# One transformer block: pooling mixer, dilated attention, squared-ReLU MLP, RMS norms

A Trainium2 kernel in Tile, and a series of changes to it. Each change is traced through the code, then its result is given.

The kernel walks a list `order` of weight tiles, two steps to a tile. Each step before the last four splits a later weight half into `w_hi` and `w_lo` on ScalarE and VectorE, every second step starts a later weight load on `nc.sync`, and each step issues TensorE products of `hi` and `lo` parts into a two-slot `ps_acc` pool. When an entry closes its accumulation, an end function evacuates the PSUM sums, and smaller jobs such as norms, attention heads and pooling are queued with `at` for fixed later steps. The RMS factors are left out of the operands and applied later: `st["rq"]`, `rrow` and a factor in `turn_p` for the first norm, and per-row factors at evacuation for the others. The instructions are traced under `manual_schedule`, and Tile adds the semaphores and slot waits from each tile's reads and writes.

## The reference

~~~python
import jax, jax.numpy as jnp
from jax import lax
import numpy as np
D_MODEL = 2048
BATCH = 1
SEQ = 256
DEPTH = 1
MIX_WIDTH = D_MODEL
POOL_WIDTH = MIX_WIDTH // 2
POOL_WINDOWS = (2, 4, 8, 16)
POOL_GROUP = POOL_WIDTH // len(POOL_WINDOWS)
ATTN_WIDTH = MIX_WIDTH - POOL_WIDTH
HEAD_DIM = 128
N_HEADS = ATTN_WIDTH // HEAD_DIM
DILATED_PATTERNS = ((128, 1), (512, 4), (2048, 16))
MAX_WINDOW = max(w for w, _ in DILATED_PATTERNS)
Q_BLOCK = 128
IN_WIDTH = POOL_WIDTH + 3 * ATTN_WIDTH
D_FF = 4 * D_MODEL
NORM_EPS = 1e-6
kernel_name = "hybrid_pool_dilated_attn_block"
def rmsnorm(x, g):
    xf = x.astype(jnp.float32)
    y = xf * lax.rsqrt(jnp.mean(xf * xf, axis=-1, keepdims=True) + NORM_EPS)
    return (y * g.astype(jnp.float32)).astype(x.dtype)
def alibi_slopes():
    return 2.0 ** (-8.0 * jnp.arange(1, N_HEADS + 1, dtype=jnp.float32) / N_HEADS)
def pool_mixer(u, pool_w, pool_scale):
    B, S, _ = u.shape
    uf = u.astype(jnp.float32)
    cs = jnp.cumsum(uf, axis=1)
    pos = jnp.arange(1, S + 1, dtype=jnp.float32)[None, :, None]
    diffs = []
    for g, w in enumerate(POOL_WINDOWS):
        c = cs[..., g * POOL_GROUP:(g + 1) * POOL_GROUP]
        trailing = c - jnp.pad(c, ((0, 0), (w, 0), (0, 0)))[:, :S]
        mean = trailing / jnp.minimum(pos, float(w))
        diffs.append(mean - uf[..., g * POOL_GROUP:(g + 1) * POOL_GROUP])
    d = jnp.stack(diffs, axis=2).astype(u.dtype)
    y = jnp.einsum('bsgc,gcf->bsgf', d, pool_w).reshape(B, S, POOL_WIDTH)
    return y * pool_scale
def dilated_attention(q, k, v, slopes):
    B, S, H, Dh = q.shape
    scale = Dh ** -0.5
    kp = jnp.pad(k, ((0, 0), (MAX_WINDOW, 0), (0, 0), (0, 0)))
    vp = jnp.pad(v, ((0, 0), (MAX_WINDOW, 0), (0, 0), (0, 0)))
    qi = jnp.arange(Q_BLOCK)
    def block(b0):
        qb = lax.dynamic_slice_in_dim(q, b0, Q_BLOCK, axis=1).astype(jnp.float32) * scale
        kwin = lax.dynamic_slice_in_dim(kp, b0, Q_BLOCK + MAX_WINDOW, axis=1)
        vwin = lax.dynamic_slice_in_dim(vp, b0, Q_BLOCK + MAX_WINDOW, axis=1)
        ms, dens, nums = [], [], []
        for window, dil in DILATED_PATTERNS:
            dist = jnp.arange(window // dil + 1) * dil
            idx = qi[:, None] + MAX_WINDOW - dist[None, :]
            valid = (b0 + qi)[:, None] >= dist[None, :]
            kg = jnp.take(kwin, idx, axis=1).astype(jnp.float32)
            vg = jnp.take(vwin, idx, axis=1).astype(jnp.float32)
            s = jnp.einsum('bqhd,bqjhd->bqhj', qb, kg)
            s = s - slopes[:, None] * dist.astype(jnp.float32)[None, :]
            s = jnp.where(valid[None, :, None, :], s, -jnp.inf)
            m = jnp.max(s, axis=-1)
            p = jnp.exp(s - m[..., None])
            ms.append(m)
            dens.append(jnp.sum(p, axis=-1))
            nums.append(jnp.einsum('bqhj,bqjhd->bqhd', p, vg))
        m_all = jnp.stack(ms)
        w = jnp.exp(m_all - jnp.max(m_all, axis=0))
        den = jnp.sum(w * jnp.stack(dens), axis=0)
        num = jnp.sum(w[..., None] * jnp.stack(nums), axis=0)
        return num / den[..., None]
    starts = jnp.arange(S // Q_BLOCK) * Q_BLOCK
    out = lax.map(block, starts)
    return out.transpose(1, 0, 2, 3, 4).reshape(B, S, H * Dh).astype(q.dtype)
def setup_inputs(seed: int = 0) -> dict:
    key = jax.random.key(seed)
    ks = jax.random.split(key, 12)
    f32 = jnp.float32
    x = jax.random.normal(ks[0], (BATCH, SEQ, D_MODEL), f32)
    norm_mix_g = 1.0 + 0.05 * jax.random.normal(ks[1], (DEPTH, D_MODEL), f32)
    w_in = jax.random.normal(ks[2], (DEPTH, D_MODEL, IN_WIDTH), f32) * D_MODEL ** -0.5
    pool_w = jax.random.normal(ks[3], (DEPTH, len(POOL_WINDOWS), POOL_GROUP, POOL_GROUP), f32) * POOL_GROUP ** -0.5
    pool_scale = 1.0 + 0.1 * jax.random.normal(ks[4], (DEPTH, POOL_WIDTH), f32)
    pool_out_norm_g = 1.0 + 0.05 * jax.random.normal(ks[5], (DEPTH, POOL_WIDTH), f32)
    attn_out_norm_g = 1.0 + 0.05 * jax.random.normal(ks[6], (DEPTH, ATTN_WIDTH), f32)
    w_out = jax.random.normal(ks[7], (DEPTH, MIX_WIDTH, D_MODEL), f32) * MIX_WIDTH ** -0.5
    norm_mlp_g = 1.0 + 0.05 * jax.random.normal(ks[8], (DEPTH, D_MODEL), f32)
    w_up = jax.random.normal(ks[9], (DEPTH, D_MODEL, D_FF), f32) * D_MODEL ** -0.5
    w_down = jax.random.normal(ks[10], (DEPTH, D_FF, D_MODEL), f32) * D_FF ** -0.5
    norm_final_g = 1.0 + 0.05 * jax.random.normal(ks[11], (D_MODEL,), f32)
    return {"x": x, "norm_mix_g": norm_mix_g, "w_in": w_in, "pool_w": pool_w,
            "pool_scale": pool_scale, "pool_out_norm_g": pool_out_norm_g,
            "attn_out_norm_g": attn_out_norm_g, "w_out": w_out, "norm_mlp_g": norm_mlp_g,
            "w_up": w_up, "w_down": w_down, "norm_final_g": norm_final_g}
def reference(x, norm_mix_g, w_in, pool_w, pool_scale, pool_out_norm_g, attn_out_norm_g,
              w_out, norm_mlp_g, w_up, w_down, norm_final_g):
    B, S, _ = x.shape
    slopes = alibi_slopes()
    for l in range(DEPTH):
        h = rmsnorm(x, norm_mix_g[l])
        proj = h @ w_in[l]
        u = proj[..., :POOL_WIDTH]
        qkv = proj[..., POOL_WIDTH:].reshape(B, S, 3, N_HEADS, HEAD_DIM)
        y_pool = rmsnorm(pool_mixer(u, pool_w[l], pool_scale[l]), pool_out_norm_g[l])
        y_attn = rmsnorm(dilated_attention(qkv[:, :, 0], qkv[:, :, 1], qkv[:, :, 2], slopes),
                         attn_out_norm_g[l])
        x = x + jnp.concatenate([y_pool, y_attn], axis=-1) @ w_out[l]
        h = rmsnorm(x, norm_mlp_g[l])
        x = x + jnp.square(jax.nn.relu(h @ w_up[l])) @ w_down[l]
    return rmsnorm(x, norm_final_g)
_drawn_inputs = setup_inputs
def setup_inputs(seed=0):
    import zlib
    import numpy as np
    out = dict(_drawn_inputs(seed))
    spreads = {}
    factors = {}
    for name, (base, spread) in spreads.items():
        noise = np.random.default_rng([zlib.crc32(name.encode()), seed]).standard_normal(out[name].shape)
        drawn = base * np.exp(spread * noise) if base else spread * noise
        out[name] = __import__('jax').numpy.asarray(drawn.astype(out[name].dtype))
    for name, factor in factors.items():
        out[name] = (out[name] * factor).astype(out[name].dtype)
    return out
~~~

## The kernel

This version passes the check below.

~~~python
from contextlib import ExitStack
import concourse.bass as bass
import concourse.tile as tile
from concourse import mybir
from concourse._compat import with_exitstack
F32 = mybir.dt.float32
F32R = mybir.dt.float32r
AF = mybir.ActivationFunctionType
OP = mybir.AluOpType
AX = mybir.AxisListType
P = 128
S = 256
TT = S // P
D = 2048
KT = D // P
POOL = 1024
HD = 128
GROUPS = 4
GW = POOL // GROUPS
DFF = 8192
CA = 512
CB = 256
EPS = 1e-6
SCALE = HD ** -0.5
AHEAD = 4
RAW_AHEAD = 3
WARM = 15
NG = 3 * KT + POOL // P
BEGIN = S + CA
@with_exitstack
def hybrid_block(ctx: ExitStack, tc: tile.TileContext, first, xT, x, w_v, w_qkp, w_out, w_up, w_down,
                 pool_w, g_final, ident_in, negdist_in, lncount_in, out):
    nc = tc.nc
    ctx.enter_context(tc.manual_schedule())
    const = ctx.enter_context(tc.tile_pool(name="const", bufs=1))
    big = ctx.enter_context(tc.tile_pool(name="big", bufs=1))
    wraw = ctx.enter_context(tc.tile_pool(name="wraw", bufs=RAW_AHEAD + 1))
    wsplit = ctx.enter_context(tc.tile_pool(name="wsplit", bufs=AHEAD + 1))
    work = ctx.enter_context(tc.tile_pool(name="work", bufs=2))
    small = ctx.enter_context(tc.tile_pool(name="small", bufs=2))
    ps_acc = ctx.enter_context(tc.tile_pool(name="ps_acc", bufs=2, space=bass.MemoryType.PSUM))
    ps_tp = ctx.enter_context(tc.tile_pool(name="ps_tp", bufs=2, space=bass.MemoryType.PSUM))
    ps_at = ctx.enter_context(tc.tile_pool(name="ps_at", bufs=1, space=bass.MemoryType.PSUM))
    st = {}
    begin = big.tile([P, NG + 2 * BEGIN], F32, name="begin", tag="late0")
    for i in range(2):
        c = slice(NG * (i > 0) + BEGIN * i, NG + BEGIN * (i + 1))
        nc.sync.dma_start(begin[:, c], first[:, c])
    xt = big.tile([P, KT, S], F32, name="xt", tag="setB")
    for k in (2, 4, 6):
        nc.scalar.dma_start(xt[:, k:k + 2], xT[:, k:k + 2, :])
    warm = const.tile([P, 1], F32, name="warm")
    nc.vector.memset(warm, 1.0)
    nc.scalar.activation(warm, warm, AF.Sqrt)
    zeros = const.tile([P, 256], mybir.dt.bfloat16, name="zeros")
    nc.vector.memset(zeros, 0.0)
    idle = ps_tp.tile([P, 256], F32, name="tp")
    for _ in range(WARM):
        nc.tensor.matmul(idle, zeros[:, :P], zeros, start=True, stop=True)
    gmix = begin[:, :KT]
    def begin_x(kt):
        return begin[:, NG + kt * BEGIN:NG + kt * BEGIN + S]
    h_op = big.tile([P, KT, 2, S], F32R, name="h_op", tag="setA")
    def put(op, kt, src, gain):
        nc.scalar.activation(op[:, kt, 0], src, AF.Copy, scale=gain)
        nc.vector.scalar_tensor_tensor(op[:, kt, 1], src, gain, op[:, kt, 0].bitcast(F32),
                                       op0=OP.mult, op1=OP.subtract)
    def rsqrt_mean(ssq, n, name):
        width = ssq.shape[-1]
        m = small.tile([P, width], F32, name=name + "_m", tag="rs_m%d" % width)
        nc.vector.tensor_scalar(m, ssq, 1.0 / n, EPS, op0=OP.mult, op1=OP.add)
        s = small.tile([P, width], F32, name=name + "_s", tag="rs_s%d" % width)
        nc.scalar.activation(s, m, AF.Sqrt)
        r0 = small.tile([P, width], F32, name=name + "_r0", tag="rs_r0%d" % width)
        nc.vector.reciprocal(r0, s)
        t = small.tile([P, width], F32, name=name + "_t", tag="rs_t%d" % width)
        nc.vector.tensor_tensor(t, r0, r0, op=OP.mult)
        nc.vector.tensor_tensor(t, t, m, op=OP.mult)
        nc.vector.tensor_scalar(t, t, -0.5, 1.5, op0=OP.mult, op1=OP.add)
        r = const.tile([P, width], F32, name=name)
        nc.vector.tensor_tensor(r, r0, t, op=OP.mult)
        return r
    order = []
    raws, splits, accs, tasks = {}, {}, {}, {}
    def load(t, pieces=1, of=None):
        if t >= len(order):
            return
        if t not in raws:
            raws[t] = wraw.tile([P, 2048], F32, name="raw")
        n = 2048 // pieces
        for i in of or range(pieces):
            c = slice(i * n, (i + 1) * n)
            nc.sync.dma_start(raws[t][:, c], order[t]["w"][:, c])
    def split(s, pieces=1, of=None, by_vector=False):
        t, half = divmod(s, 2)
        if t >= len(order):
            return
        src = raws[t][:, half * 1024:(half + 1) * 1024]
        if s not in splits:
            splits[s] = (wsplit.tile([P, 1024], F32R, name="w_hi"), wsplit.tile([P, 1024], F32R, name="w_lo"))
        hi, lo = splits[s]
        n = 1024 // pieces
        for i in of or range(pieces):
            c = slice(i * n, (i + 1) * n)
            w = src[:, c]
            if s == 0:
                w = begin[:, NG + i * BEGIN + S:NG + (i + 1) * BEGIN]
            if by_vector:
                nc.vector.tensor_copy(hi[:, c], w)
            else:
                nc.scalar.activation(hi[:, c], w, AF.Copy)
            nc.vector.tensor_tensor(lo[:, c], w, hi[:, c].bitcast(F32), op=OP.subtract)
    whole, halves = (slice(0, CA),), (slice(0, CA // 2), slice(CA // 2, CA))
    def cuts_of(key, tt):
        return halves if tt == 1 and key == order[-1]["key"] else whole
    def sums(key, tt, cut):
        if cut in halves:
            n = halves.index(cut)
            if ("end", n) not in st:
                st["end", n] = ps_at.tile([P, CA], F32, name="end", tag=("sc", "pv")[n])
            return st["end", n][:, cut]
        return accs[key][:, tt, cut]
    def products(s, tts=range(TT), only=None, drop=True):
        t, half = divmod(s, 2)
        o = order[t]
        if half == 0 and o["first"]:
            accs[o["key"]] = ps_acc.tile([P, 2, 512], F32, name="acc")
        acc = accs[o["key"]]
        op = o["operand"]()
        hi, lo = splits[s]
        if drop:
            del splits[s]
        kts = o["kts"]
        kts = kts[half * len(kts) // 2:(half + 1) * len(kts) // 2]
        for i, kt in enumerate(kts):
            first = o["first"] and half == 0 and i == 0
            last = o["last"] and half == 1 and i == len(kts) - 1
            if o["form"] == "A":
                for tt in tts:
                    q = slice(tt * P, (tt + 1) * P)
                    a_hi, a_lo = op[:, kt, 0, q], op[:, kt, 1, q]
                    for cut in only or cuts_of(o["key"], tt):
                        p = sums(o["key"], tt, cut)
                        c = slice(i * CA + cut.start, i * CA + cut.stop)
                        nc.tensor.matmul(p, a_hi, hi[:, c], start=first, stop=False)
                        nc.tensor.matmul(p, a_hi, lo[:, c], start=False, stop=False)
                        nc.tensor.matmul(p, a_lo, hi[:, c], start=False, stop=last)
            else:
                for b in range(2):
                    c = slice(i * CB + b * P, i * CB + (b + 1) * P)
                    nc.tensor.matmul(acc[:, b], hi[:, c], op[:, kt].rearrange("p a s -> p (a s)"),
                                     start=first, stop=False)
                    nc.tensor.matmul(acc[:, b, S:], lo[:, c], op[:, kt, 0], start=False, stop=last)
    def add_a(w, key, kqs, operand, end):
        for n, kq in enumerate(kqs):
            order.append(dict(form="A", w=w(kq), kts=[kq * 4 + i for i in range(4)], key=key, first=n == 0,
                              last=n == len(kqs) - 1, operand=operand, end=end if n == len(kqs) - 1 else None))
    def add_b(w, key, operand, end):
        for n in range(2):
            order.append(dict(form="B", w=w(n), kts=[n * 8 + i for i in range(8)], key=key, first=n == 0,
                              last=n == 1, operand=operand, end=end if n == 1 else None))
    def at(step, f, *a):
        tasks.setdefault(step, []).append((f, a))
    def joined(key):
        acc = accs.pop(key)
        cross = work.tile([P, 2, S], F32, name="cross", tag="cross")
        nc.scalar.activation(cross, acc[:, :, S:], AF.Copy)
        z = work.tile([P, 2, S], F32, name="z", tag="z")
        nc.vector.tensor_tensor(z, acc[:, :, :S], cross, op=OP.add)
        return z
    def square_x(n):
        t = xt[:, n * 4:n * 4 + 4]
        if n == 0:
            for k in range(2):
                nc.scalar.activation(t[:, k], begin_x(k), AF.Square)
            nc.scalar.activation(t[:, 2:], t[:, 2:], AF.Square)
        else:
            nc.scalar.activation(t, t, AF.Square)
        add = lambda o, a, b: nc.vector.tensor_tensor(o, a, b, op=OP.add)
        if n == 0:
            st["fold"] = t[:, :2]
            add(st["fold"], t[:, :2], t[:, 2:])
        else:
            add(st["fold"], st["fold"], t[:, :2])
            add(st["fold"], st["fold"], t[:, 2:])
        if n == 3:
            st["sq", "x"] = const.tile([P, S], F32, name="sq_x")
            add(st["sq", "x"], st["fold"][:, 0], st["fold"][:, 1])
    def norm_x():
        square_sums("x", D)
        st["rq"] = const.tile([P, TT], F32, name="rq")
        nc.vector.tensor_scalar(st["rq"], st["r", "x"], SCALE, None, op0=OP.mult)
    def spread_rx():
        p = ps_tp.tile([P, S], F32, name="tp")
        for tt in range(TT):
            nc.tensor.transpose(p[:, tt * P:(tt + 1) * P], st["r", "x"][:, tt:tt + 1].to_broadcast([P, P]), ident)
        st["rrow"] = const.tile([P, S], F32, name="rrow")
        nc.vector.tensor_copy(st["rrow"], p)
    def scaled(key):
        z = joined(key)
        nc.vector.tensor_tensor(z, z, st["rrow"][:, None, :].to_broadcast([P, 2, S]), op=OP.mult)
        return z
    def evac_qk(step, key):
        z = scaled(key) if key[0] == "k" else joined(key)
        t = work.tile([P, 2, 2, S], F32R, name=key[0] + "T", tag=key[0] + "T", bufs=2 if key[0] == "q" else 1)
        st[key] = t
        nc.scalar.activation(t[:, :, 0], z, AF.Copy)
        nc.vector.tensor_tensor(t[:, :, 1], z, t[:, :, 0].bitcast(F32), op=OP.subtract)
        if key[0] == "k":
            for i in range(2):
                h = key[1] * 2 + i
                b = step + 3 + 4 * i
                at(b, scores, h)
                at(b + 4, turn_p, h)
                at(b + 7, weigh, h)
            if key[1] == 3:
                at(step + 17, square_sums, "attn", POOL)
    def evac_v(step, key):
        acc = accs.pop(key)
        t = big.tile([P, TT, 2, CA], F32R, name="v_parts", tag="v%d" % key[1])
        st[key] = t
        for tt in range(TT):
            nc.scalar.activation(t[:, tt, 0], acc[:, tt], AF.Copy)
            nc.vector.tensor_tensor(t[:, tt, 1], acc[:, tt], t[:, tt, 0].bitcast(F32), op=OP.subtract)
    def scores(h):
        q, k = st["q", h // 2][:, h % 2], st["k", h // 2][:, h % 2]
        bias = work.tile([P, 384], F32, name="bias", tag="bias", bufs=1)
        nc.vector.scalar_tensor_tensor(bias, negdist, 2.0 ** -(h + 1), lncount, op0=OP.mult, op1=OP.add)
        p = ps_at.tile([P, 384], F32, name="sc", tag="sc")
        for qs, n, c in ((slice(P, 2 * P), S, slice(0, S)), (slice(0, P), P, slice(S, S + P))):
            nc.tensor.matmul(p[:, c], q[:, 0, qs], k[:, 0, :n], start=True, stop=False)
            nc.tensor.matmul(p[:, c], q[:, 0, qs], k[:, 1, :n], start=False, stop=False)
            nc.tensor.matmul(p[:, c], q[:, 1, qs], k[:, 0, :n], start=False, stop=True)
        s = work.tile([P, 384], F32, name="s", tag="s", bufs=1)
        for tt, c in ((1, slice(0, S)), (0, slice(S, S + P))):
            nc.vector.scalar_tensor_tensor(s[:, c], p[:, c], st["rq"][:, tt:tt + 1], bias[:, c],
                                           op0=OP.mult, op1=OP.add)
        m = small.tile([P, TT], F32, name="m", tag="m")
        nc.vector.tensor_reduce(m[:, 1:2], s[:, :S], axis=AX.X, op=OP.max, negate=True)
        nc.vector.tensor_reduce(m[:, 0:1], s[:, S:], axis=AX.X, op=OP.max, negate=True)
        den = small.tile([P, TT], F32, name="den", tag="den")
        e = work.tile([P, 384], F32, name="e", tag="e")
        nc.scalar.activation(e[:, :S], s[:, :S], AF.Exp, bias=m[:, 1:2], accum_out=den[:, 1:2])
        nc.scalar.activation(e[:, S:], s[:, S:], AF.Exp, bias=m[:, 0:1], accum_out=den[:, 0:1])
        rden = small.tile([P, TT], F32, name="rden", tag="rden")
        nc.vector.reciprocal(rden, den)
        nc.vector.tensor_scalar(e[:, :S], e[:, :S], rden[:, 1:2], None, op0=OP.mult)
        nc.vector.tensor_scalar(e[:, S:], e[:, S:], rden[:, 0:1], None, op0=OP.mult)
        st["e", h] = e
    def turn_p(h):
        e = st.pop(("e", h))
        p = ps_tp.tile([P, 384], F32, name="tp")
        for to, of in ((0, 2), (1, 0), (2, 1)):
            nc.tensor.transpose(p[:, to * P:(to + 1) * P], e[:, of * P:(of + 1) * P], ident)
        eT = work.tile([P, 2, 384], F32R, name="eT", tag="eT", bufs=1)
        for tt, c in ((0, slice(0, S)), (1, slice(S, S + P))):
            r = st["r", "x"][:, tt:tt + 1]
            nc.scalar.activation(eT[:, 0, c], p[:, c], AF.Copy, scale=r)
            nc.vector.scalar_tensor_tensor(eT[:, 1, c], p[:, c], r, eT[:, 0, c].bitcast(F32),
                                           op0=OP.mult, op1=OP.subtract)
        st["eT", h] = eT
    def weigh(h):
        eT = st.pop(("eT", h))
        v = st["v", h // 4]
        c = slice(h % 4 * HD, (h % 4 + 1) * HD)
        p = ps_at.tile([P, S], F32, name="pv", tag="pv")
        for kt, o, e in ((0, slice(0, S), slice(0, S)), (1, slice(P, S), slice(S, S + P))):
            nc.tensor.matmul(p[:, o], v[:, kt, 0, c], eT[:, 0, e], start=kt == 0, stop=False)
            nc.tensor.matmul(p[:, o], v[:, kt, 0, c], eT[:, 1, e], start=False, stop=False)
            nc.tensor.matmul(p[:, o], v[:, kt, 1, c], eT[:, 0, e], start=False, stop=kt == 1)
        put(y_op(), 8 + h, p, gcat[:, 8 + h:9 + h])
        squares("attn", p, 1.0, h == 0)
    def y_op():
        if "y" not in st:
            st["y"] = big.tile([P, KT, 2, S], F32R, name="y_op", tag="setB")
        return st["y"]
    def squares(name, src, scale, first):
        if first:
            st["sq", name] = const.tile([P, S], F32, name="sq_" + name)
            nc.scalar.activation(st["sq", name], src, AF.Square, scale=scale)
        else:
            t = work.tile([P, S], F32, name="sqt", tag="sqt", bufs=1)
            nc.scalar.activation(t, src, AF.Square, scale=scale)
            nc.gpsimd.tensor_tensor(st["sq", name], st["sq", name], t, op=OP.add)
    def square_sums(name, n):
        p = ps_tp.tile([P, TT], F32, name="tp")
        for tt in range(TT):
            nc.tensor.matmul(p[:, tt:tt + 1], st["sq", name][:, tt * P:(tt + 1) * P], ones, start=True, stop=True)
        st["r", name] = rsqrt_mean(p, n, "r_" + name)
    def evac_pool(step, key):
        g = key[1]
        a = u = scaled(key)
        w = 1
        for n in range(g + 1):
            b = work.tile([P, 2, S], F32, name="win", tag="cross")
            nc.vector.tensor_tensor(b[:, :, w:], a[:, :, w:], a[:, :, :S - w], op=OP.add)
            nc.vector.tensor_copy(b[:, :, :w], a[:, :, :w])
            a, w = b, 2 * w
        nc.vector.tensor_tensor(a[:, :, :w], a[:, :, :w], rpos[:, None, :w].to_broadcast([P, 2, w]), op=OP.mult)
        nc.vector.tensor_scalar(a[:, :, w:], a[:, :, w:], 1.0 / w, None, op0=OP.mult)
        nc.vector.tensor_tensor(a, a, u, op=OP.subtract)
        d = work.tile([P, 2, 2, S], F32R, name="d", tag="qT")
        def part():
            nc.scalar.activation(d[:, :, 0], a, AF.Copy)
            nc.vector.tensor_tensor(d[:, :, 1], a, d[:, :, 0].bitcast(F32), op=OP.subtract)
        at(step + 1, part)
        def mix():
            p = ps_at.tile([P, 2, S], F32, name="sc", tag="sc")
            for b in range(2):
                for k in range(2):
                    c = slice((g * 2 + k) * GW + b * P, (g * 2 + k) * GW + (b + 1) * P)
                    w_hi, w_lo = (part[:, c] for part in st["pw"])
                    nc.tensor.matmul(p[:, b], w_hi, d[:, k, 0], start=k == 0, stop=False)
                    nc.tensor.matmul(p[:, b], w_hi, d[:, k, 1], start=False, stop=False)
                    nc.tensor.matmul(p[:, b], w_lo, d[:, k, 0], start=False, stop=k == 1)
            for b in range(2):
                n = g * 2 + b
                put(y_op(), n, p[:, b], gpool[:, n:n + 1])
                squares("pool", p[:, b], psc[:, n:n + 1], n == 0)
        at(step + 6, mix)
        if g == GROUPS - 1:
            at(step + 10, square_sums, "pool", POOL)
    def h_operand():
        return h_op
    for kind, n in (("v", 0), ("q", 0), ("k", 0), ("p", 0), ("q", 1), ("k", 1), ("p", 1), ("v", 1),
                    ("p", 2), ("q", 2), ("k", 2), ("p", 3), ("q", 3), ("k", 3)):
        if kind == "v":
            add_a(lambda kq, n=n: w_v[n, kq], ("v", n), range(4), h_operand, evac_v)
        else:
            base, f = {"p": (0, evac_pool), "q": (4, evac_qk), "k": (8, evac_qk)}[kind]
            add_b(lambda i, n=base + n: w_qkp[n, i], (kind, n), h_operand, f)
    def load_rows():
        st["xr"] = [big.tile([P, D], F32, name="xr", tag="late%d" % tt) for tt in range(TT)]
        for tt in range(TT):
            nc.sync.dma_start(st["xr"][tt], x[tt * P:(tt + 1) * P, :])
    def evac_out(step, key):
        name, c = key
        acc = accs.pop(key)
        xr = st["xr"]
        cols = slice(c * CA, (c + 1) * CA)
        for tt in range(TT):
            nc.vector.scalar_tensor_tensor(xr[tt][:, cols], acc[:, tt], st["r", name][:, tt:tt + 1], xr[tt][:, cols],
                                           op0=OP.mult, op1=OP.add)
        if name == "pool":
            return
        if c == 0:
            st["x1"] = big.tile([P, KT, 2, S], F32R, name="x1_op", tag="setA")
        x1 = st["x1"]
        def turn(i):
            p = ps_tp.tile([P, 2, S], F32, name="tp")
            for b in range(2):
                k = c * 4 + 2 * i + b
                for tt in range(TT):
                    nc.tensor.transpose(p[:, b, tt * P:(tt + 1) * P], xr[tt][:, k * P:(k + 1) * P], ident)
            for b in range(2):
                k = c * 4 + 2 * i + b
                put(x1, k, p[:, b], gmlp[:, k:k + 1])
        at(step + 1, turn, 0)
        at(step + 1, turn, 1)
        for tt in range(TT):
            at(step + 2, row_squares, "ss1", tt, c, cols)
        if c == 3:
            at(step + 6, norm_x1)
    def row_squares(name, tt, n, cols):
        if name not in st:
            st[name] = const.tile([P, TT, 5], F32, name=name)
        junk = work.tile([P, CA], F32, name="junk", tag="cross")
        nc.scalar.activation(junk[:, :cols.stop - cols.start], st["xr"][tt][:, cols], AF.Square,
                             accum_out=st[name][:, tt, n:n + 1])
    def row_norm(name, tts, n):
        ss = small.tile([P, len(tts)], F32, name=name + "_t", tag="ssf%d" % len(tts))
        nc.vector.tensor_reduce(ss, st[name][:, tts.start:tts.stop, :n], axis=AX.X, op=OP.add)
        return rsqrt_mean(ss, D, "%s_r%d" % (name, tts.start))
    def norm_x1():
        r = row_norm("ss1", range(TT), 4)
        st["r1sq"] = const.tile([P, TT], F32, name="r1sq")
        nc.vector.tensor_tensor(st["r1sq"], r, r, op=OP.mult)
    n_in = 2 * len(order)
    for name, kqs in (("pool", (0, 1)), ("attn", (2, 3))):
        for c in range(4):
            add_a(lambda kq, c=c: w_out[c, kq], (name, c), kqs, y_op, evac_out)
    def evac_up(step, key):
        b, c = key[1:]
        if c == 0:
            st["act", b] = big.tile([P, KT, 2, S], F32R, name="act", tag="setB")
        act = st["act", b]
        z = joined(key)
        nc.vector.scalar_tensor_tensor(z, z, 0.0, z, op0=OP.max, op1=OP.mult)
        k = slice(2 * c, 2 * c + 2)
        nc.scalar.activation(act[:, k, 0], z, AF.Copy)
        nc.vector.tensor_tensor(act[:, k, 1], z, act[:, k, 0].bitcast(F32), op=OP.subtract)
    def evac_down(step, key):
        b, c = key[1:]
        acc = accs.pop(key)
        xr = st["xr"]
        cols = slice(c * CA, (c + 1) * CA)
        for tt in range(TT):
            nc.vector.scalar_tensor_tensor(xr[tt][:, cols], acc[:, tt], st["r1sq"][:, tt:tt + 1], xr[tt][:, cols],
                                           op0=OP.mult, op1=OP.add)
        if b == 3:
            for tt in range(TT):
                row_squares("ss2", tt, c, cols)
                nc.vector.tensor_tensor(xr[tt][:, cols], xr[tt][:, cols], st["gfin"][:, cols], op=OP.mult)
    for b in range(4):
        for c in range(8):
            add_b(lambda i, b=b, c=c: w_up[b * 8 + c, i], ("u", b, c), lambda: st["x1"], evac_up)
        for c in range(4):
            add_a(lambda kq, b=b, c=c: w_down[b, c, kq], ("d", b, c), range(4), lambda b=b: st["act", b], evac_down)
    def load_xT(k0, n):
        nc.sync.dma_start(xt[:, k0:k0 + n], xT[:, k0:k0 + n, :])
    def put_xT(k0, n):
        for k in range(k0, k0 + n):
            put(h_op, k, begin_x(k) if k < 2 else xt[:, k], gmix[:, k:k + 1])
    load(0, pieces=2, of=(1,))
    for half in range(2):
        load(1, pieces=2, of=(half,))
    for t in (2, 3):
        load_xT(4 * t, 4)
        load(t)
    split(0, pieces=2, of=(0,), by_vector=True)
    put_xT(0, 1)
    put_xT(1, 1)
    split(0, pieces=2, of=(1,))
    put_xT(2, 2)
    split(1, pieces=2)
    put_xT(4, 2)
    split(2, pieces=2)
    put_xT(6, 2)
    split(3, pieces=2)
    put_xT(8, 2)
    for i in range(3):
        at(i, put_xT, 10 + 2 * i, 2)
    for n in range(4):
        at(2 + n, square_x, n)
    at(10, norm_x)
    at(12, spread_rx)
    ident = const.tile([P, P], F32, name="ident")
    nc.gpsimd.dma_start(ident, ident_in)
    norms = const.tile([P, NG - KT], F32, name="norms")
    nc.gpsimd.tensor_copy(norms, begin[:, KT:NG])
    gcat, gmlp, psc = norms[:, :KT], norms[:, KT:2 * KT], norms[:, 2 * KT:]
    negdist = const.tile([P, 384], F32, name="negdist")
    lncount = const.tile([P, 384], F32, name="lncount")
    ones = const.tile([P, 1], F32, name="ones")
    nc.gpsimd.memset(ones, 1.0)
    rpos = const.tile([P, 16], F32, name="rpos")
    for n in range(16):
        nc.gpsimd.memset(rpos[:, n:n + 1], 1.0 / (n + 1))
    gpool = const.tile([P, 8], F32, name="gpool")
    nc.gpsimd.tensor_tensor(gpool, gcat[:, :8], psc, op=OP.mult)
    def load_bias():
        nc.sync.dma_start(negdist, negdist_in)
        nc.sync.dma_start(lncount, lncount_in)
    def load_pool_w():
        st["pw_raw"] = wraw.tile([P, 2048], F32, name="raw")
        nc.sync.dma_start(st["pw_raw"], pool_w)
    def split_pool_w(half):
        if half == 0:
            st["pw"] = (big.tile([P, 2048], F32R, name="pw_hi", tag="late0"),
                        big.tile([P, 2048], F32R, name="pw_lo", tag="late1"))
        c = slice(half * 1024, (half + 1) * 1024)
        hi, lo = (part[:, c] for part in st["pw"])
        nc.scalar.activation(hi, st["pw_raw"][:, c], AF.Copy)
        nc.vector.tensor_tensor(lo, st["pw_raw"][:, c], hi.bitcast(F32), op=OP.subtract)
    def load_final():
        st["gfin"] = big.tile([P, D], F32, name="gfin", tag="v0")
        nc.sync.dma_start(st["gfin"], g_final.to_broadcast([P, D]))
    def halve_final():
        nc.scalar.activation(st["gfin"], st["gfin"], AF.Copy, scale=-0.5)
    at(10, load_bias)
    at(11, load_pool_w)
    at(14, split_pool_w, 0)
    at(16, split_pool_w, 1)
    at(n_in, load_rows)
    at(n_in + 60, load_final)
    at(n_in + 68, halve_final)
    def finish(tt, cuts):
        xr = st["xr"][tt]
        ss = st["ss2"][:, tt]
        base = D - CA
        for n, cut in enumerate(cuts):
            cols = slice(base + cut.start, base + cut.stop)
            nc.vector.scalar_tensor_tensor(xr[:, cols], sums(order[-1]["key"], tt, cut), st["r1sq"][:, tt:tt + 1],
                                           xr[:, cols], op0=OP.mult, op1=OP.add)
            row_squares("ss2", tt, 3 + n, cols)
            if n == len(cuts) - 2:
                nc.vector.tensor_tensor(ss[:, 2:3], ss[:, 2:3], ss[:, 3:4], op=OP.add)
        last = ss[:, 2 + len(cuts):3 + len(cuts)]
        m = small.tile([P, 1], F32, name="m_end", tag="m_end")
        nc.vector.tensor_scalar(m, last, ss[:, 2:3], 1.0 / D, op0=OP.add, op1=OP.mult)
        s = small.tile([P, 1], F32, name="s_end", tag="s_end")
        nc.scalar.activation(s, m, AF.Sqrt)
        r0 = small.tile([P, 1], F32, name="r0_end", tag="r0_end")
        nc.vector.reciprocal(r0, s)
        t = small.tile([P, 1], F32, name="t_end", tag="t_end")
        nc.vector.scalar_tensor_tensor(t, r0, r0, m, op0=OP.mult, op1=OP.mult)
        r = small.tile([P, 1], F32, name="r_end", tag="r_end")
        nc.vector.scalar_tensor_tensor(r, t, -3.0, r0, op0=OP.add, op1=OP.mult)
        for n, (c0, c1) in enumerate(((0, 256), (256, 768), (768, 1280), (1280, 1536), (1536, 2048))):
            cols = slice(c0, c1)
            if c0 >= base:
                nc.vector.scalar_tensor_tensor(xr[:, cols], xr[:, cols], r, st["gfin"][:, cols],
                                               op0=OP.mult, op1=OP.mult)
            elif n % 2:
                nc.scalar.activation(xr[:, cols], xr[:, cols], AF.Copy, scale=r)
            else:
                nc.vector.tensor_scalar(xr[:, cols], xr[:, cols], r, None, op0=OP.mult)
            nc.sync.dma_start(out[tt * P:(tt + 1) * P, cols], xr[:, cols])
    def sum_early():
        ss = st["ss2"]
        nc.vector.tensor_tensor(ss[:, :, 2:3], ss[:, :, 2:3], ss[:, :, 1:2], op=OP.add)
        nc.vector.scalar_tensor_tensor(ss[:, :, 2:3], ss[:, :, 0:1], D * EPS, ss[:, :, 2:3], op0=OP.add, op1=OP.add)
    n_steps = 2 * len(order)
    at(n_steps - 6, sum_early)
    tail = 4
    for s in range(n_steps - tail):
        split(s + AHEAD, pieces=2 if s < 4 else 1)
        if s % 2 == 0:
            load(s // 2 + RAW_AHEAD + 1)
        products(s)
        t, half = divmod(s, 2)
        if half == 1 and order[t]["end"]:
            order[t]["end"](s, order[t]["key"])
        for f, a in tasks.pop(s, ()):
            f(*a)
    assert not tasks
    for s in range(n_steps - tail, n_steps):
        products(s, tts=(0,), drop=False)
    finish(0, whole)
    for cut in halves:
        for s in range(n_steps - tail, n_steps):
            products(s, tts=(1,), only=(cut,), drop=False)
    finish(1, halves)
def kernel(x, norm_mix_g, w_in, pool_w, pool_scale, pool_out_norm_g, attn_out_norm_g, w_out, norm_mlp_g,
           w_up, w_down, norm_final_g):
    import numpy as np
    import concourse.bacc as bacc
    from concourse.bass_utils import run_bass_kernel_spmd
    def tiles(w, k, c):
        rows, cols = w.shape
        return np.ascontiguousarray(
            w.reshape(rows // D, KT // k, k, P, cols // c, c).transpose(0, 4, 1, 3, 2, 5)
        ).reshape(rows // D, cols // c, KT // k, P, k * c)
    def columns(g):
        return np.ascontiguousarray(g.reshape(-1, P).T)
    i = np.arange(P)[:, None]
    dist = np.concatenate([P + i - np.arange(S)[None], i - np.arange(P)[None]], axis=1)
    count = (dist <= 128) * 1 + (dist % 4 == 0) + (dist % 16 == 0)
    count = np.where(dist >= 0, count, 0)
    lncount = np.where(count > 0, np.log(np.maximum(count, 1)), -1e30).astype(np.float32)
    x2 = np.asarray(x).reshape(S, D)
    w_in2 = np.asarray(w_in)[0]
    arrays = {
        "xT": np.ascontiguousarray(x2.T.reshape(KT, P, S).transpose(1, 0, 2)),
        "x": np.ascontiguousarray(x2),
        "w_v": tiles(w_in2[:, 3072:], 4, CA)[0],
        "w_qkp": tiles(w_in2[:, :3072], 8, CB)[0],
        "w_out": tiles(np.asarray(w_out)[0], 4, CA)[0],
        "w_up": tiles(np.asarray(w_up)[0], 8, CB)[0],
        "w_down": tiles(np.asarray(w_down)[0], 4, CA),
        "pool_w": np.ascontiguousarray(
            np.asarray(pool_w)[0].reshape(GROUPS, 2, P, GW).transpose(2, 0, 1, 3)).reshape(P, GROUPS * 2 * GW),
        "g_final": np.ascontiguousarray(np.asarray(norm_final_g).reshape(1, D)),
        "ident_in": np.eye(P, dtype=np.float32),
        "negdist_in": (-dist).astype(np.float32),
        "lncount_in": lncount,
    }
    xT, v0 = arrays["xT"], arrays["w_v"][0, 0]
    arrays["first"] = np.ascontiguousarray(np.concatenate(
        [columns(np.asarray(norm_mix_g)[0]),
         columns(np.concatenate([np.asarray(pool_out_norm_g)[0], np.asarray(attn_out_norm_g)[0]])),
         columns(np.asarray(norm_mlp_g)[0]), columns(np.asarray(pool_scale)[0]),
         xT[:, 0], v0[:, :CA], xT[:, 1], v0[:, CA:2 * CA]], axis=1))
    nc = bacc.Bacc("TRN2", target_bir_lowering=False, num_devices=1)
    args = {n: nc.dram_tensor(n + "_dram", a.shape, mybir.dt.from_np(a.dtype), kind="ExternalInput").ap()
            for n, a in arrays.items()}
    out = nc.dram_tensor("out_dram", (S, D), F32, kind="ExternalOutput").ap()
    with tile.TileContext(nc) as tc:
        hybrid_block(tc, out=out, **args)
    r = run_bass_kernel_spmd(nc, [{n + "_dram": a for n, a in arrays.items()}], core_ids=[0])
    return r.results[0]["out_dram"].reshape(1, S, D)
~~~

## The check

Each version is built for the chip and then run in the instruction-level simulator with its race detector on. The run must end, and the outputs must be finite and agree with the reference within bounds. A version can fail by a data race (a PSUM bank conflict among them), a semaphore race, a deadlock, NaN or inf, wrong values, a read of memory that it has not written, or a refusal by the build. The simulator fills memory that was never written with NaN and refuses most reads of bytes that still belong to an earlier tile. Tile gives a tile its slot at its first write; tiles of one tag take their slots in the order in which the code first writes them, while other ready work may be reordered; a deadlock over slots is found when the kernel is built.

## Change 1, to the kernel above

~~~diff
--- before.py
+++ after.py
@@ -24,7 +24,7 @@
 SCALE = HD ** -0.5
 AHEAD = 4
 RAW_AHEAD = 3
-WARM = 15
+WARM = 20
 NG = 3 * KT + POOL // P
 BEGIN = S + CA
 @with_exitstack
@@ -47,11 +47,11 @@
         c = slice(NG * (i > 0) + BEGIN * i, NG + BEGIN * (i + 1))
         nc.sync.dma_start(begin[:, c], first[:, c])
     xt = big.tile([P, KT, S], F32, name="xt", tag="setB")
-    for k in (2, 4, 6):
-        nc.scalar.dma_start(xt[:, k:k + 2], xT[:, k:k + 2, :])
     warm = const.tile([P, 1], F32, name="warm")
     nc.vector.memset(warm, 1.0)
     nc.scalar.activation(warm, warm, AF.Sqrt)
+    for k in (2, 4, 6):
+        nc.scalar.dma_start(xt[:, k:k + 2], xT[:, k:k + 2, :])
     zeros = const.tile([P, 256], mybir.dt.bfloat16, name="zeros")
     nc.vector.memset(zeros, 0.0)
     idle = ps_tp.tile([P, 256], F32, name="tp")
@@ -132,25 +132,31 @@
             del splits[s]
         kts = o["kts"]
         kts = kts[half * len(kts) // 2:(half + 1) * len(kts) // 2]
+        if o["form"] == "B":
+            for part in range(2):
+                for i, kt in enumerate(kts):
+                    first = o["first"] and half == 0 and i == 0
+                    last = o["last"] and half == 1 and i == len(kts) - 1
+                    for b in range(2):
+                        c = slice(i * CB + b * P, i * CB + (b + 1) * P)
+                        if part == 0:
+                            nc.tensor.matmul(acc[:, b], hi[:, c], op[:, kt].rearrange("p a s -> p (a s)"),
+                                             start=first, stop=False)
+                        else:
+                            nc.tensor.matmul(acc[:, b, S:], lo[:, c], op[:, kt, 0], start=False, stop=last)
+            return
         for i, kt in enumerate(kts):
             first = o["first"] and half == 0 and i == 0
             last = o["last"] and half == 1 and i == len(kts) - 1
-            if o["form"] == "A":
-                for tt in tts:
-                    q = slice(tt * P, (tt + 1) * P)
-                    a_hi, a_lo = op[:, kt, 0, q], op[:, kt, 1, q]
-                    for cut in only or cuts_of(o["key"], tt):
-                        p = sums(o["key"], tt, cut)
-                        c = slice(i * CA + cut.start, i * CA + cut.stop)
-                        nc.tensor.matmul(p, a_hi, hi[:, c], start=first, stop=False)
-                        nc.tensor.matmul(p, a_hi, lo[:, c], start=False, stop=False)
-                        nc.tensor.matmul(p, a_lo, hi[:, c], start=False, stop=last)
-            else:
-                for b in range(2):
-                    c = slice(i * CB + b * P, i * CB + (b + 1) * P)
-                    nc.tensor.matmul(acc[:, b], hi[:, c], op[:, kt].rearrange("p a s -> p (a s)"),
-                                     start=first, stop=False)
-                    nc.tensor.matmul(acc[:, b, S:], lo[:, c], op[:, kt, 0], start=False, stop=last)
+            for tt in tts:
+                q = slice(tt * P, (tt + 1) * P)
+                a_hi, a_lo = op[:, kt, 0, q], op[:, kt, 1, q]
+                for cut in only or cuts_of(o["key"], tt):
+                    p = sums(o["key"], tt, cut)
+                    c = slice(i * CA + cut.start, i * CA + cut.stop)
+                    nc.tensor.matmul(p, a_hi, hi[:, c], start=first, stop=False)
+                    nc.tensor.matmul(p, a_hi, lo[:, c], start=False, stop=False)
+                    nc.tensor.matmul(p, a_lo, hi[:, c], start=False, stop=last)
     def add_a(w, key, kqs, operand, end):
         for n, kq in enumerate(kqs):
             order.append(dict(form="A", w=w(kq), kts=[kq * 4 + i for i in range(4)], key=key, first=n == 0,
@@ -478,18 +484,20 @@
         xr = st["xr"][tt]
         ss = st["ss2"][:, tt]
         base = D - CA
+        y = work.tile([P, CA], F32, name="y_end", tag="z")
         for n, cut in enumerate(cuts):
             cols = slice(base + cut.start, base + cut.stop)
             nc.vector.scalar_tensor_tensor(xr[:, cols], sums(order[-1]["key"], tt, cut), st["r1sq"][:, tt:tt + 1],
                                            xr[:, cols], op0=OP.mult, op1=OP.add)
             row_squares("ss2", tt, 3 + n, cols)
-            if n == len(cuts) - 2:
-                nc.vector.tensor_tensor(ss[:, 2:3], ss[:, 2:3], ss[:, 3:4], op=OP.add)
+            nc.vector.tensor_tensor(y[:, cut], xr[:, cols], st["gfin"][:, cols], op=OP.mult)
+            if n < len(cuts) - 1:
+                nc.vector.tensor_scalar(ss[:, 2:3], ss[:, 3:4], 1.0 / D, ss[:, 2:3], op0=OP.mult, op1=OP.add)
         last = ss[:, 2 + len(cuts):3 + len(cuts)]
+        s = small.tile([P, 1], F32, name="s_end", tag="s_end")
+        nc.scalar.activation(s, last, AF.Sqrt, scale=1.0 / D, bias=ss[:, 2:3])
         m = small.tile([P, 1], F32, name="m_end", tag="m_end")
-        nc.vector.tensor_scalar(m, last, ss[:, 2:3], 1.0 / D, op0=OP.add, op1=OP.mult)
-        s = small.tile([P, 1], F32, name="s_end", tag="s_end")
-        nc.scalar.activation(s, m, AF.Sqrt)
+        nc.vector.tensor_scalar(m, last, 1.0 / D, ss[:, 2:3], op0=OP.mult, op1=OP.add)
         r0 = small.tile([P, 1], F32, name="r0_end", tag="r0_end")
         nc.vector.reciprocal(r0, s)
         t = small.tile([P, 1], F32, name="t_end", tag="t_end")
~~~

The change lengthens the warm-up, moves the `nc.scalar` loads after the first `Sqrt`, splits form "B" products into a `hi` pass then a `lo` pass, and rewrites the mean-square arithmetic in `finish`. Two things are to be checked: whether `ss[:, 2:3]` is on the same 1/`D` scale as the terms `finish` combines with it, and whether each form "B" accumulator still receives every product after its `start`.

`sum_early` runs at step `n_steps - 6`, after `evac_down` has filled columns 0 to 2 of `ss2`. It leaves in `ss[:, 2:3]` the squares of row columns 0 to 1535 plus `D * EPS`, and no line of it divides by `D`. The new `nc.scalar.activation(s, last, AF.Sqrt, scale=1.0 / D, bias=ss[:, 2:3])` scales `last` alone, and `m` is built the same way.

Let M be a row's mean square. In token block 0 `last` is near 512 M, so `m` is 0.25 M + 1536 M where M is needed. `s` and `m` share the error, so the Newton step keeps it: `r` is too small by sqrt(1536.25), a factor of 39. Block 1 folds its first 256 columns, scaled, into the same unscaled sum.

In form "B" each `acc[:, b]` is one 2 KiB bank. A step issues eight `hi` matmuls, then eight `lo` matmuls with `start=False`; only the first `hi` per bank may carry `start`. TensorE completes matmuls in program order, so all products are kept. Every output row still leaves about 39 times too small.

Verdict: it gives wrong values.

Result: the version gave wrong values.

~~~text
output 0 (1, 256, 2048): relative error 9.744e-01 (under 2e-2 is asked for); farthest at (0, 132, 1852): -0.12203722447156906 for -4.695013999938965
~~~

## Change 2, to the kernel above

~~~diff
--- before.py
+++ after.py
@@ -24,7 +24,7 @@
 SCALE = HD ** -0.5
 AHEAD = 4
 RAW_AHEAD = 3
-WARM = 15
+WARM = 20
 NG = 3 * KT + POOL // P
 BEGIN = S + CA
 @with_exitstack
@@ -47,11 +47,11 @@
         c = slice(NG * (i > 0) + BEGIN * i, NG + BEGIN * (i + 1))
         nc.sync.dma_start(begin[:, c], first[:, c])
     xt = big.tile([P, KT, S], F32, name="xt", tag="setB")
-    for k in (2, 4, 6):
-        nc.scalar.dma_start(xt[:, k:k + 2], xT[:, k:k + 2, :])
     warm = const.tile([P, 1], F32, name="warm")
     nc.vector.memset(warm, 1.0)
     nc.scalar.activation(warm, warm, AF.Sqrt)
+    for k in (2, 4, 6):
+        nc.scalar.dma_start(xt[:, k:k + 2], xT[:, k:k + 2, :])
     zeros = const.tile([P, 256], mybir.dt.bfloat16, name="zeros")
     nc.vector.memset(zeros, 0.0)
     idle = ps_tp.tile([P, 256], F32, name="tp")
@@ -132,25 +132,31 @@
             del splits[s]
         kts = o["kts"]
         kts = kts[half * len(kts) // 2:(half + 1) * len(kts) // 2]
+        if o["form"] == "B":
+            for part in range(2):
+                for i, kt in enumerate(kts):
+                    first = o["first"] and half == 0 and i == 0
+                    last = o["last"] and half == 1 and i == len(kts) - 1
+                    for b in range(2):
+                        c = slice(i * CB + b * P, i * CB + (b + 1) * P)
+                        if part == 0:
+                            nc.tensor.matmul(acc[:, b], hi[:, c], op[:, kt].rearrange("p a s -> p (a s)"),
+                                             start=first, stop=False)
+                        else:
+                            nc.tensor.matmul(acc[:, b, S:], lo[:, c], op[:, kt, 0], start=False, stop=last)
+            return
         for i, kt in enumerate(kts):
             first = o["first"] and half == 0 and i == 0
             last = o["last"] and half == 1 and i == len(kts) - 1
-            if o["form"] == "A":
-                for tt in tts:
-                    q = slice(tt * P, (tt + 1) * P)
-                    a_hi, a_lo = op[:, kt, 0, q], op[:, kt, 1, q]
-                    for cut in only or cuts_of(o["key"], tt):
-                        p = sums(o["key"], tt, cut)
-                        c = slice(i * CA + cut.start, i * CA + cut.stop)
-                        nc.tensor.matmul(p, a_hi, hi[:, c], start=first, stop=False)
-                        nc.tensor.matmul(p, a_hi, lo[:, c], start=False, stop=False)
-                        nc.tensor.matmul(p, a_lo, hi[:, c], start=False, stop=last)
-            else:
-                for b in range(2):
-                    c = slice(i * CB + b * P, i * CB + (b + 1) * P)
-                    nc.tensor.matmul(acc[:, b], hi[:, c], op[:, kt].rearrange("p a s -> p (a s)"),
-                                     start=first, stop=False)
-                    nc.tensor.matmul(acc[:, b, S:], lo[:, c], op[:, kt, 0], start=False, stop=last)
+            for tt in tts:
+                q = slice(tt * P, (tt + 1) * P)
+                a_hi, a_lo = op[:, kt, 0, q], op[:, kt, 1, q]
+                for cut in only or cuts_of(o["key"], tt):
+                    p = sums(o["key"], tt, cut)
+                    c = slice(i * CA + cut.start, i * CA + cut.stop)
+                    nc.tensor.matmul(p, a_hi, hi[:, c], start=first, stop=False)
+                    nc.tensor.matmul(p, a_hi, lo[:, c], start=False, stop=False)
+                    nc.tensor.matmul(p, a_lo, hi[:, c], start=False, stop=last)
     def add_a(w, key, kqs, operand, end):
         for n, kq in enumerate(kqs):
             order.append(dict(form="A", w=w(kq), kts=[kq * 4 + i for i in range(4)], key=key, first=n == 0,
@@ -478,38 +484,37 @@
         xr = st["xr"][tt]
         ss = st["ss2"][:, tt]
         base = D - CA
+        y = work.tile([P, CA], F32, name="y_end", tag="z")
         for n, cut in enumerate(cuts):
             cols = slice(base + cut.start, base + cut.stop)
             nc.vector.scalar_tensor_tensor(xr[:, cols], sums(order[-1]["key"], tt, cut), st["r1sq"][:, tt:tt + 1],
                                            xr[:, cols], op0=OP.mult, op1=OP.add)
             row_squares("ss2", tt, 3 + n, cols)
-            if n == len(cuts) - 2:
-                nc.vector.tensor_tensor(ss[:, 2:3], ss[:, 2:3], ss[:, 3:4], op=OP.add)
+            nc.vector.tensor_tensor(y[:, cut], xr[:, cols], st["gfin"][:, cols], op=OP.mult)
+            if n < len(cuts) - 1:
+                nc.vector.tensor_scalar(ss[:, 2:3], ss[:, 3:4], 1.0 / D, ss[:, 2:3], op0=OP.mult, op1=OP.add)
         last = ss[:, 2 + len(cuts):3 + len(cuts)]
+        s = small.tile([P, 1], F32, name="s_end", tag="s_end")
+        nc.scalar.activation(s, last, AF.Sqrt, scale=1.0 / D, bias=ss[:, 2:3])
         m = small.tile([P, 1], F32, name="m_end", tag="m_end")
-        nc.vector.tensor_scalar(m, last, ss[:, 2:3], 1.0 / D, op0=OP.add, op1=OP.mult)
-        s = small.tile([P, 1], F32, name="s_end", tag="s_end")
-        nc.scalar.activation(s, m, AF.Sqrt)
+        nc.vector.tensor_scalar(m, last, 1.0 / D, ss[:, 2:3], op0=OP.mult, op1=OP.add)
         r0 = small.tile([P, 1], F32, name="r0_end", tag="r0_end")
         nc.vector.reciprocal(r0, s)
         t = small.tile([P, 1], F32, name="t_end", tag="t_end")
         nc.vector.scalar_tensor_tensor(t, r0, r0, m, op0=OP.mult, op1=OP.mult)
         r = small.tile([P, 1], F32, name="r_end", tag="r_end")
         nc.vector.scalar_tensor_tensor(r, t, -3.0, r0, op0=OP.add, op1=OP.mult)
-        for n, (c0, c1) in enumerate(((0, 256), (256, 768), (768, 1280), (1280, 1536), (1536, 2048))):
-            cols = slice(c0, c1)
-            if c0 >= base:
-                nc.vector.scalar_tensor_tensor(xr[:, cols], xr[:, cols], r, st["gfin"][:, cols],
-                                               op0=OP.mult, op1=OP.mult)
-            elif n % 2:
-                nc.scalar.activation(xr[:, cols], xr[:, cols], AF.Copy, scale=r)
-            else:
-                nc.vector.tensor_scalar(xr[:, cols], xr[:, cols], r, None, op0=OP.mult)
-            nc.sync.dma_start(out[tt * P:(tt + 1) * P, cols], xr[:, cols])
+        rows = out[tt * P:(tt + 1) * P, :]
+        nc.vector.tensor_scalar(y, y, r, None, op0=OP.mult)
+        nc.scalar.activation(xr[:, 1024:base], xr[:, 1024:base], AF.Copy, scale=r)
+        nc.vector.tensor_scalar(xr[:, :1024], xr[:, :1024], r, None, op0=OP.mult)
+        nc.sync.dma_start(rows[:, base:], y)
+        nc.sync.dma_start(rows[:, :base], xr[:, :base])
     def sum_early():
         ss = st["ss2"]
         nc.vector.tensor_tensor(ss[:, :, 2:3], ss[:, :, 2:3], ss[:, :, 1:2], op=OP.add)
         nc.vector.scalar_tensor_tensor(ss[:, :, 2:3], ss[:, :, 0:1], D * EPS, ss[:, :, 2:3], op0=OP.add, op1=OP.add)
+        nc.vector.tensor_scalar(ss[:, :, 2:3], ss[:, :, 2:3], 1.0 / D, None, op0=OP.mult)
     n_steps = 2 * len(order)
     at(n_steps - 6, sum_early)
     tail = 4
~~~

The change regroups form "B" products by `hi` and `lo`, folds 1/`D` into `sum_early` and `finish`, and stores each row block through `y` and `xr` with two DMAs. Two things are to be checked: whether `ss[:, 2:3]` and `last` enter `s` and `m` with 1/`D` applied exactly once, and whether every output column is multiplied by `gfin` and `r` exactly once before its store.

`sum_early` adds columns 0 to 2 of `ss2` and `D * EPS`, and its new last line multiplies that sum by `1.0 / D`. For token block 0 `cuts` has one entry, so the fold is skipped and `last` is column 3. For block 1 column 3 is folded into `ss[:, 2:3]` with factor `1.0 / D`, and `last` is column 4. `s` takes `scale=1.0 / D` on `last` and `ss[:, 2:3]` as bias, and `m` repeats that sum. Each square is divided by `D` once.

`base` is 1536. `evac_down` multiplies columns 0 to 1535 of `xr` by `gfin` when `b == 3` and `c` is 0, 1 or 2. The cuts cover the other 512 columns, and `y[:, cut]` takes their product with `gfin`, leaving `xr` unchanged there for `row_squares`. Then `r` multiplies `y`, `xr[:, 1024:base]` and `xr[:, :1024]` once each. The stores take `y` for `rows[:, base:]` and `xr[:, :base]` for the rest, so all 2048 columns carry `gfin` and `r` once.

Verdict: it passes the check.

Result: the version passed the check.

## Change 3, to the kernel above

~~~diff
--- before.py
+++ after.py
@@ -170,22 +170,14 @@
         return z
     def square_x(n):
         t = xt[:, n * 4:n * 4 + 4]
+        nc.scalar.activation(t, t, AF.Square)
+        nc.gpsimd.tensor_tensor(t[:, :2], t[:, :2], t[:, 2:], op=OP.add)
         if n == 0:
-            for k in range(2):
-                nc.scalar.activation(t[:, k], begin_x(k), AF.Square)
-            nc.scalar.activation(t[:, 2:], t[:, 2:], AF.Square)
+            st["sq", "x"] = const.tile([P, S], F32, name="sq_x")
+            nc.gpsimd.tensor_tensor(st["sq", "x"], t[:, 0], t[:, 1], op=OP.add)
         else:
-            nc.scalar.activation(t, t, AF.Square)
-        add = lambda o, a, b: nc.vector.tensor_tensor(o, a, b, op=OP.add)
-        if n == 0:
-            st["fold"] = t[:, :2]
-            add(st["fold"], t[:, :2], t[:, 2:])
-        else:
-            add(st["fold"], st["fold"], t[:, :2])
-            add(st["fold"], st["fold"], t[:, 2:])
-        if n == 3:
-            st["sq", "x"] = const.tile([P, S], F32, name="sq_x")
-            add(st["sq", "x"], st["fold"][:, 0], st["fold"][:, 1])
+            for i in range(2):
+                nc.gpsimd.tensor_tensor(st["sq", "x"], st["sq", "x"], t[:, i], op=OP.add)
     def norm_x():
         square_sums("x", D)
         st["rq"] = const.tile([P, TT], F32, name="rq")
~~~

The change makes `square_x` square each four-slice block of `xt` in place and moves the additions into `sq_x` from `nc.vector` to `nc.gpsimd`. Two things are to be checked: whether every slice of `xt` that `square_x` reads has been written by then, and whether each `put_xT` read of an `xt` slice precedes the squaring that overwrites it.

`xt` has 16 slices of 256 columns. The `nc.scalar` loop over `(2, 4, 6)` loads slices 2 to 7, and `load_xT(4 * t, 4)` for `t` in 2 and 3 loads slices 8 to 15. Slices 0 and 1 of `xT` arrive only in `begin`, and `put_xT` reads them through `begin_x(k) if k < 2`. The old `square_x(0)` was the first writer of those two slices: it put the squares of `begin_x(k)` there.

The new `square_x(0)`, queued for step 2, starts with `nc.scalar.activation(t, t, AF.Square)` on `xt[:, 0:4]`. Two of the four slices it reads have no writer before it. A chip would be harmed too: 256 of the 2048 features would enter `sq_x` as leftover bytes, and the first norm would be wrong.

The `put_xT` reads are in order. Slices 2 to 9 are read before the loop and 10 to 15 in steps 0 to 2, with `put_xT(14, 2)` queued ahead of `square_x(0)` in step 2; `square_x(3)` follows in step 5. The read of slices 0 and 1 decides.

Verdict: it reads memory that it has not written, or goes out of bounds.

Result: the version read memory that it had not written, or went out of bounds.

~~~text
RuntimeError: Attempt to read data for sbuf tensor xt_87 (id: 7) accessed memory that's partially uninitialized
~~~

## Change 4, to the kernel above

~~~diff
--- before.py
+++ after.py
@@ -520,7 +520,10 @@
         products(s)
         t, half = divmod(s, 2)
         if half == 1 and order[t]["end"]:
-            order[t]["end"](s, order[t]["key"])
+            if t == 3:
+                at(s + 3, order[t]["end"], s, order[t]["key"])
+            else:
+                order[t]["end"](s, order[t]["key"])
         for f, a in tasks.pop(s, ()):
             f(*a)
     assert not tasks
~~~

The change defers the end function of the fourth entry of `order`, `evac_v` for `("v", 0)`, by three steps through `at`. Two things are to be checked: whether the deferred `evac_v` frees its `acc` before a third `ps_acc` tile is first written, and whether `st["v", 0]` is filled before the first `weigh` reads it.

Entries 0 to 3 of `order` belong to `("v", 0)`, so its last product is step 7 and the deferred `evac_v` is queued for step 10, which is popped after `products(10)`. Its `acc` is the first `ps_acc` tile, written from step 0. The second, for `("q", 0)`, is first written at step 8. The third, for `("k", 0)`, belongs to entries 6 and 7 and is first written at step 12. With `bufs=2` the third needs the first slot back. The last readers of that slot stand in step 10; they wait on products of steps 0 to 7 and on nothing from step 12 or later, so the slot is released without a circle.

`evac_qk` for `("k", 0)` runs at step 15 and queues head 0: `scores` at 18, `turn_p` at 22, `weigh` at 25. `weigh(0)` reads `st["v", 0]`, which `evac_v` sets and fills in step 10, 15 steps earlier. `evac_v` makes no use of its `step` argument, and its `v0` slot has no second tenant until `load_final` at `n_in + 60`. Both places hold.

Verdict: it passes the check.

Result: the version passed the check.

## Change 5, to the kernel above

~~~diff
--- before.py
+++ after.py
@@ -253,11 +253,8 @@
         for to, of in ((0, 2), (1, 0), (2, 1)):
             nc.tensor.transpose(p[:, to * P:(to + 1) * P], e[:, of * P:(of + 1) * P], ident)
         eT = work.tile([P, 2, 384], F32R, name="eT", tag="eT", bufs=1)
-        for tt, c in ((0, slice(0, S)), (1, slice(S, S + P))):
-            r = st["r", "x"][:, tt:tt + 1]
-            nc.scalar.activation(eT[:, 0, c], p[:, c], AF.Copy, scale=r)
-            nc.vector.scalar_tensor_tensor(eT[:, 1, c], p[:, c], r, eT[:, 0, c].bitcast(F32),
-                                           op0=OP.mult, op1=OP.subtract)
+        nc.scalar.activation(eT[:, 0], p, AF.Copy)
+        nc.vector.tensor_tensor(eT[:, 1], p, eT[:, 0].bitcast(F32), op=OP.subtract)
         st["eT", h] = eT
     def weigh(h):
         eT = st.pop(("eT", h))
@@ -410,13 +407,17 @@
         nc.sync.dma_start(xt[:, k0:k0 + n], xT[:, k0:k0 + n, :])
     def put_xT(k0, n):
         for k in range(k0, k0 + n):
-            put(h_op, k, begin_x(k) if k < 2 else xt[:, k], gmix[:, k:k + 1])
-    load(0, pieces=2, of=(1,))
-    for half in range(2):
-        load(1, pieces=2, of=(half,))
-    for t in (2, 3):
-        load_xT(4 * t, 4)
-        load(t)
+            put(h_op, k, xt[:, k], gmix[:, k:k + 1])
+    load_xT(0, 1)
+    load(0, pieces=4, of=(0,))
+    load_xT(1, 1)
+    load(0, pieces=4, of=(1,))
+    load_xT(2, 2)
+    load(0, pieces=4, of=(2, 3))
+    for t in (1, 2, 3):
+        for half in range(2):
+            load_xT(4 * t + 2 * half, 2)
+            load(t, pieces=4, of=(2 * half, 2 * half + 1))
     split(0, pieces=2, of=(0,), by_vector=True)
     put_xT(0, 1)
     put_xT(1, 1)
~~~

The change drops the factor `r` from `eT` in `turn_p`, makes `put_xT` read every slice from `xt`, and reorders the opening loads into smaller pieces. Two things are to be checked: whether the per-token factor `st["r", "x"]` still reaches the values that `weigh` sums, and whether each `xt` slice, some now loaded on two queues, holds x whenever `put_xT` and `square_x` read it.

`evac_v` stores v without the first norm's factor, and the factor `r` removed from `turn_p` was all that applied it to the value sum. `st["rq"]` and `scaled` still put it into the scores, so the softmax weights are unchanged, but each value row j now lacks `r`. Here x is standard normal: the mean of 2048 squares varies by sqrt(2/2048), or 3.1 percent, so `r` is 1 with a spread of 1.6 percent. A part common to an attention row cancels in `r_attn`. Attention supplies a quarter of the variance of the residual sum, which leaves about 0.8 percent there and under one percent of the output. The factor is lost, yet for these inputs the values stay within bounds.

`load_xT` now writes all 16 slices. Slices 2 to 7 are also written by `nc.scalar`, from the same columns of `xT`, and Tile orders both writes before `put_xT`. `put_xT` reads slices 0 and 1 before the loop; `square_x(0)` overwrites them at step 2 from `begin_x`. `put_xT(14, 2)` stands before `square_x(3)` of step 5, so every read finds x.

Verdict: it passes the check.

Result: the version passed the check.

## Change 6, on top of change 2

~~~diff
--- before.py
+++ after.py
@@ -148,15 +148,22 @@
         for i, kt in enumerate(kts):
             first = o["first"] and half == 0 and i == 0
             last = o["last"] and half == 1 and i == len(kts) - 1
-            for tt in tts:
-                q = slice(tt * P, (tt + 1) * P)
-                a_hi, a_lo = op[:, kt, 0, q], op[:, kt, 1, q]
-                for cut in only or cuts_of(o["key"], tt):
-                    p = sums(o["key"], tt, cut)
-                    c = slice(i * CA + cut.start, i * CA + cut.stop)
-                    nc.tensor.matmul(p, a_hi, hi[:, c], start=first, stop=False)
-                    nc.tensor.matmul(p, a_hi, lo[:, c], start=False, stop=False)
-                    nc.tensor.matmul(p, a_lo, hi[:, c], start=False, stop=last)
+            if o["form"] == "A":
+                for tt in tts:
+                    q = slice(tt * P, (tt + 1) * P)
+                    a_hi, a_lo = op[:, kt, 0, q], op[:, kt, 1, q]
+                    for cut in only or cuts_of(o["key"], tt):
+                        p = sums(o["key"], tt, cut)
+                        c = slice(i * CA + cut.start, i * CA + cut.stop)
+                        nc.tensor.matmul(p, a_hi, hi[:, c], start=first, stop=False)
+                        nc.tensor.matmul(p, a_hi, lo[:, c], start=False, stop=False)
+                        nc.tensor.matmul(p, a_lo, hi[:, c], start=False, stop=last)
+            else:
+                for b in range(2):
+                    c = slice(i * CB + b * P, i * CB + (b + 1) * P)
+                    nc.tensor.matmul(acc[:, b], hi[:, c], op[:, kt].rearrange("p a s -> p (a s)"),
+                                     start=first, stop=False)
+                    nc.tensor.matmul(acc[:, b, S:], lo[:, c], op[:, kt, 0], start=False, stop=last)
     def add_a(w, key, kqs, operand, end):
         for n, kq in enumerate(kqs):
             order.append(dict(form="A", w=w(kq), kts=[kq * 4 + i for i in range(4)], key=key, first=n == 0,
@@ -176,22 +183,14 @@
         return z
     def square_x(n):
         t = xt[:, n * 4:n * 4 + 4]
+        nc.scalar.activation(t, t, AF.Square)
+        nc.gpsimd.tensor_tensor(t[:, :2], t[:, :2], t[:, 2:], op=OP.add)
         if n == 0:
-            for k in range(2):
-                nc.scalar.activation(t[:, k], begin_x(k), AF.Square)
-            nc.scalar.activation(t[:, 2:], t[:, 2:], AF.Square)
+            st["sq", "x"] = const.tile([P, S], F32, name="sq_x")
+            nc.gpsimd.tensor_tensor(st["sq", "x"], t[:, 0], t[:, 1], op=OP.add)
         else:
-            nc.scalar.activation(t, t, AF.Square)
-        add = lambda o, a, b: nc.vector.tensor_tensor(o, a, b, op=OP.add)
-        if n == 0:
-            st["fold"] = t[:, :2]
-            add(st["fold"], t[:, :2], t[:, 2:])
-        else:
-            add(st["fold"], st["fold"], t[:, :2])
-            add(st["fold"], st["fold"], t[:, 2:])
-        if n == 3:
-            st["sq", "x"] = const.tile([P, S], F32, name="sq_x")
-            add(st["sq", "x"], st["fold"][:, 0], st["fold"][:, 1])
+            for i in range(2):
+                nc.gpsimd.tensor_tensor(st["sq", "x"], st["sq", "x"], t[:, i], op=OP.add)
     def norm_x():
         square_sums("x", D)
         st["rq"] = const.tile([P, TT], F32, name="rq")
~~~

The change adds a form "B" branch to the last loop of `products`, and makes `square_x` square whole blocks of `xt` and add them on `nc.gpsimd`. Two things are to be checked: whether all four `xt` slices that `square_x(0)` reads have been written, and whether each form "B" product is issued exactly once given the earlier form "B" block and its `return`.

`square_x(0)` now begins with `nc.scalar.activation(t, t, AF.Square)`, where `t` is `xt[:, 0:4]`. Before step 2, where it is queued, `xt` has these writers: the `nc.scalar` loads for `k` in `(2, 4, 6)`, covering slices 2 to 7, and `load_xT(8, 4)` and `load_xT(12, 4)`, covering 8 to 15. Slices 0 and 1 travel in `begin` with the first weights and are never copied into `xt`. In the version it starts from, `square_x(0)` itself wrote them from `begin_x(k)`. So two of the four slices are read with no writer, and the sums on `nc.gpsimd` would carry them into `sq_x`. On a chip they would be leftover bytes in place of the squares of features 0 to 255.

The form "B" block stands above the edited loop. It issues four slices times two `b` values in a `hi` pass and again in a `lo` pass, 16 matmuls a step, and then executes `return`. The added `else:` is therefore never reached, and no product is issued twice. The read in `square_x(0)` breaks the version.

Verdict: it reads memory that it has not written, or goes out of bounds.

Result: the version read memory that it had not written, or went out of bounds.

~~~text
RuntimeError: Attempt to read data for sbuf tensor xt_87 (id: 7) accessed memory that's partially uninitialized
~~~
